# A change to a kernel

A Trainium2 kernel in Tile for eight cores. Each change is traced through the code before it is run; then its result is given, and at the end why.

## The reference

~~~python
import math
import jax, jax.numpy as jnp
from jax import lax
import numpy as np
D_MODEL = 2048
BATCH = 1
SEQ = 256
DEPTH = 1
N_META = 16
N_HEADS = 8
N_KV_HEADS = 2
HEAD_DIM = 128
ATTN_WIDTH = N_HEADS * HEAD_DIM
KV_WIDTH = N_KV_HEADS * HEAD_DIM
N_IDX_HEADS = 16
IDX_DIM = 64
TOPK_MAX = 256
CONV_WIDTH = D_MODEL // 2
CONV_K = 3
D_FF = 5632
ROPE_THETA = 500000.0
ROT_DIV = 4
Q_BLOCK = 128
EPS = 1e-6
kernel_name = "hybrid_dsa_shortconv_macaron_block"
SPLITS = [ATTN_WIDTH, KV_WIDTH, KV_WIDTH, N_IDX_HEADS * IDX_DIM, IDX_DIM, N_IDX_HEADS,
          CONV_WIDTH, CONV_WIDTH, CONV_WIDTH, D_MODEL, D_MODEL]
IN_COLS = int(sum(SPLITS))
SPLIT_POINTS = [int(v) for v in np.cumsum(SPLITS)[:-1]]
def rms_norm(x, g):
    xf = x.astype(jnp.float32)
    y = xf * lax.rsqrt(jnp.mean(xf * xf, axis=-1, keepdims=True) + EPS)
    return (y * g.astype(jnp.float32)).astype(x.dtype)
def swiglu(x, w_gate, w_up, w_down):
    return (jax.nn.silu(x @ w_gate) * (x @ w_up)) @ w_down
def rope_tables(n_pos, rot_dim):
    inv = ROPE_THETA ** (-jnp.arange(0, rot_dim, 2, dtype=jnp.float32) / rot_dim)
    ang = jnp.arange(n_pos, dtype=jnp.float32)[:, None] * inv[None, :]
    return jnp.cos(ang), jnp.sin(ang)
def partial_rope(x, cos, sin):
    half = cos.shape[-1]
    rot = 2 * half
    x1 = x[..., :half].astype(jnp.float32)
    x2 = x[..., half:rot].astype(jnp.float32)
    c = cos[None, :, None, :]
    s = sin[None, :, None, :]
    r1 = (x1 * c - x2 * s).astype(x.dtype)
    r2 = (x2 * c + x1 * s).astype(x.dtype)
    return jnp.concatenate([r1, r2, x[..., rot:]], axis=-1)
def causal_depthwise_conv(x, w, b):
    y = lax.conv_general_dilated(
        x, w[:, None, :].astype(x.dtype), window_strides=(1,),
        padding=[(CONV_K - 1, 0)], dimension_numbers=('NWC', 'WIO', 'NWC'),
        feature_group_count=x.shape[-1])
    return y + b.astype(x.dtype)
def dsa_sparse_attention(q, k, v, q_idx, k_idx, w_idx, k_sel):
    B, T = q.shape[0], q.shape[1]
    n_blk = -(-T // Q_BLOCK)
    Tp = n_blk * Q_BLOCK
    pad = Tp - T
    rep = N_HEADS // N_KV_HEADS
    def to_blocks(a):
        a = jnp.pad(a, [(0, 0), (0, pad)] + [(0, 0)] * (a.ndim - 2))
        return jnp.moveaxis(a.reshape((B, n_blk, Q_BLOCK) + a.shape[2:]), 1, 0)
    qpos = jnp.arange(Tp, dtype=jnp.int32).reshape(n_blk, Q_BLOCK)
    kpos = jnp.arange(T, dtype=jnp.int32)
    def block(args):
        qb, qib, wb, pb = args
        causal = kpos[None, :] <= pb[:, None]
        dots = jnp.einsum('bqhd,bsd->bqhs', qib, k_idx)
        isc = jnp.einsum('bqhs,bqh->bqs', jax.nn.relu(dots), wb).astype(jnp.float32)
        isc = jnp.where(causal[None], isc, -jnp.inf)
        _, sel = lax.top_k(isc, k_sel)
        valid = sel <= pb[None, :, None]
        ks = jax.vmap(lambda a, i: a[i])(k, sel)
        vs = jax.vmap(lambda a, i: a[i])(v, sel)
        qg = qb.reshape(B, Q_BLOCK, N_KV_HEADS, rep, HEAD_DIM)
        s = jnp.einsum('bqgrd,bqkgd->bqgrk', qg, ks).astype(jnp.float32) * (HEAD_DIM ** -0.5)
        s = jnp.where(valid[:, :, None, None, :], s, -jnp.inf)
        p = jax.nn.softmax(s, axis=-1).astype(vs.dtype)
        o = jnp.einsum('bqgrk,bqkgd->bqgrd', p, vs)
        return o.reshape(B, Q_BLOCK, ATTN_WIDTH)
    out = lax.map(block, (to_blocks(q), to_blocks(q_idx), to_blocks(w_idx), qpos))
    out = jnp.moveaxis(out, 0, 1).reshape(B, Tp, ATTN_WIDTH)[:, :T]
    return out
def setup_float32(seed: int = 0) -> dict:
    key = jax.random.key(0)
    ks = jax.random.split(key, 20)
    f32 = jnp.float32
    def w(k, shape, fan_in):
        return jax.random.normal(k, shape, f32) * (fan_in ** -0.5)
    def gain(k, shape):
        return 1.0 + 0.02 * jax.random.normal(k, shape, f32)
    L = DEPTH
    return {
        "x": jax.random.normal(ks[0], (BATCH, SEQ, D_MODEL), f32),
        "meta_tokens": jax.random.normal(ks[1], (N_META, D_MODEL), f32),
        "ffn1_norm_g": gain(ks[2], (L, D_MODEL)),
        "ffn1_w_gate": w(ks[3], (L, D_MODEL, D_FF), D_MODEL),
        "ffn1_w_up": w(ks[4], (L, D_MODEL, D_FF), D_MODEL),
        "ffn1_w_down": w(ks[5], (L, D_FF, D_MODEL), D_FF),
        "mix_norm_g": gain(ks[6], (L, D_MODEL)),
        "w_in": w(ks[7], (L, D_MODEL, IN_COLS), D_MODEL),
        "q_norm_g": gain(ks[8], (L, HEAD_DIM)),
        "k_norm_g": gain(ks[9], (L, HEAD_DIM)),
        "conv_w": w(ks[10], (L, CONV_K, CONV_WIDTH), CONV_K),
        "conv_b": 0.01 * jax.random.normal(ks[11], (L, CONV_WIDTH), f32),
        "w_attn_branch": w(ks[12], (L, ATTN_WIDTH, D_MODEL), ATTN_WIDTH),
        "w_conv_branch": w(ks[13], (L, CONV_WIDTH, D_MODEL), CONV_WIDTH),
        "w_out": w(ks[14], (L, D_MODEL, D_MODEL), D_MODEL),
        "ffn2_norm_g": gain(ks[15], (L, D_MODEL)),
        "ffn2_w_gate": w(ks[16], (L, D_MODEL, D_FF), D_MODEL),
        "ffn2_w_up": w(ks[17], (L, D_MODEL, D_FF), D_MODEL),
        "ffn2_w_down": w(ks[18], (L, D_FF, D_MODEL), D_FF),
    }
def reference_float32(x, meta_tokens, ffn1_norm_g, ffn1_w_gate, ffn1_w_up, ffn1_w_down,
              mix_norm_g, w_in, q_norm_g, k_norm_g, conv_w, conv_b,
              w_attn_branch, w_conv_branch, w_out,
              ffn2_norm_g, ffn2_w_gate, ffn2_w_up, ffn2_w_down):
    B, S, D = x.shape
    meta = jnp.broadcast_to(meta_tokens[None].astype(x.dtype), (B, N_META, D))
    h = jnp.concatenate([meta, x], axis=1)
    T = h.shape[1]
    k_sel = min(TOPK_MAX, S // 4)
    cos_a, sin_a = rope_tables(T, HEAD_DIM // ROT_DIV)
    cos_i, sin_i = rope_tables(T, IDX_DIM // ROT_DIV)
    for l in range(DEPTH):
        u = rms_norm(h, ffn1_norm_g[l])
        h = h + 0.5 * swiglu(u, ffn1_w_gate[l], ffn1_w_up[l], ffn1_w_down[l])
        u = rms_norm(h, mix_norm_g[l])
        z = u @ w_in[l]
        q, k, v, qi, ki, wi, xc, gate_b, gate_c, ga, gc = jnp.split(z, SPLIT_POINTS, axis=-1)
        q = partial_rope(rms_norm(q.reshape(B, T, N_HEADS, HEAD_DIM), q_norm_g[l]), cos_a, sin_a)
        k = partial_rope(rms_norm(k.reshape(B, T, N_KV_HEADS, HEAD_DIM), k_norm_g[l]), cos_a, sin_a)
        v = v.reshape(B, T, N_KV_HEADS, HEAD_DIM)
        qi = partial_rope(qi.reshape(B, T, N_IDX_HEADS, IDX_DIM), cos_i, sin_i)
        ki = partial_rope(ki.reshape(B, T, 1, IDX_DIM), cos_i, sin_i)[:, :, 0]
        y_attn = dsa_sparse_attention(q, k, v, qi, ki, wi, k_sel) @ w_attn_branch[l]
        y_conv = (gate_b * causal_depthwise_conv(gate_c * xc, conv_w[l], conv_b[l])) @ w_conv_branch[l]
        merged = jax.nn.sigmoid(ga) * y_attn + jax.nn.sigmoid(gc) * y_conv
        h = h + merged @ w_out[l]
        u = rms_norm(h, ffn2_norm_g[l])
        h = h + 0.5 * swiglu(u, ffn2_w_gate[l], ffn2_w_up[l], ffn2_w_down[l])
    return h[:, N_META:]
_drawn_inputs = setup_float32
def setup_float32(seed=0):
    import zlib
    import numpy as np
    out = dict(_drawn_inputs(seed))
    spreads = {}
    factors = {'ffn1_norm_g': 4.243,
     'q_norm_g': 84.061,
     'k_norm_g': 27.85,
     'conv_b': 48.138,
     'ffn2_norm_g': 7.819}
    for name, (base, spread) in spreads.items():
        noise = np.random.default_rng([zlib.crc32(name.encode()), seed]).standard_normal(out[name].shape)
        drawn = base * np.exp(spread * noise) if base else spread * noise
        out[name] = __import__('jax').numpy.asarray(drawn.astype(out[name].dtype))
    for name, factor in factors.items():
        out[name] = (out[name] * factor).astype(out[name].dtype)
    return out
def setup_inputs():
    return {k: jnp.asarray(v).astype(jnp.bfloat16) for k, v in setup_float32(0).items()}
def reference(**inputs):
    out = reference_float32(**{k: v.astype(jnp.float32) for k, v in inputs.items()})
    return jax.tree.map(lambda v: v.astype(jnp.bfloat16), out)
~~~

## The kernel

This version passes the check below. Parts that the changes do not touch are left out, as marked.

~~~python
import ml_dtypes
import numpy as np
import concourse.bass as bass
import concourse.tile as tile
from concourse import mybir
BF = mybir.dt.bfloat16
FH = mybir.dt.float16
F32 = mybir.dt.float32
EN = mybir.EngineType
RSQRT = mybir.ActivationFunctionType.Abs_reciprocal_sqrt
ACT = mybir.ActivationFunctionType
ALU = mybir.AluOpType
AX = mybir.AxisListType
ALLC = ("core_a", "core_b", "hbm")
T = 272
NM = 16
NT = 256
EPS = 1e-6
BIG = -1e30
SQ = 32768.0
REP = -3e38
def input_shard_spec():
# ... lines 23 to 37 left out
def _rope(rot_dim):
    inv = np.float32(500000.0) ** (-np.arange(0, rot_dim, 2, dtype=np.float32) / np.float32(rot_dim))
    ang = np.arange(T, dtype=np.float32)[:, None] * inv[None, :].astype(np.float32)
    return np.cos(ang).T, np.sin(ang).T
def _rope_block(dim, copies):
    c, s = _rope(dim // 4)
    half = c.shape[0]
    cos = np.ones((dim, T), np.float32)
    sin = np.zeros((dim, T), np.float32)
    rot = np.zeros((dim, dim), np.float32)
    cos[:half], cos[half : 2 * half] = c, c
    sin[:half], sin[half : 2 * half] = s, s
    for m in range(half):
        rot[m + half, m] = -1.0
        rot[m, m + half] = 1.0
    return np.tile(cos, (copies, 1)), np.tile(sin, (copies, 1)), np.kron(np.eye(copies, dtype=np.float32), rot)
def _tables():
# ... lines 55 to 63 left out
    for c in range(8):
# ... lines 65 to 73 left out
        pcf.append(np.tile(np.array([[kk, 1.0 - kk, EPS * (EPS * kk + 1.0 - kk), SQ * (EPS * kk + 1.0 - kk)]], np.float32), (128, 1)))
    bf = np.float16
    return common.astype(bf), np.concatenate(percore, 0).astype(bf), np.concatenate(pcf, 0)
def kernel(tc: tile.TileContext, ins: dict, outs: list) -> None:
# ... lines 78 to 80 left out
    CW, PW = common_np.shape[1], percore_np.shape[1]
# ... lines 82 to 85 left out
    SYNC = mybir.DependencyInfo(mybir.DependencyClass.Sync, mybir.DependencyReason.DATA)
    x = ins["x"][0, :, :]
    out = outs[0][0, :, :]
    w_in = ins["w_in"][0, :, :]
    pid_sp = nc.sync.partition_id()
    pid_dve = nc.vector.partition_id()
    with (
        tc.tile_pool(name="wts", bufs=1) as wp,
        tc.tile_pool(name="act", bufs=1) as ap_,
        tc.tile_pool(name="tmp", bufs=2) as tp,
        tc.psum_pool(name="psum", bufs=1) as pp,
        tc.manual_schedule(engines={EN.PE, EN.Activation, EN.DVE, EN.Pool}),
    ):
        def sb(shape, dt, name, tag=None):
            return ap_.tile(shape, dt, name=name, tag=tag or name)
        def tmp(shape, dt, name, tag=None, bufs=None):
            kw = {} if bufs is None else {"bufs": bufs}
            return tp.tile(shape, dt, name=name, tag=tag or name, **kw)
        def ps(name, dt=F32, bank=0):
            return pp.tile([128, 512 if dt == F32 else 1024], dt, name=name, tag=f"b{bank}")
        hist = []
        window = [6]
        def wdma(o, i, after=None):
            d = nc.sync.dma_start(out=o, in_=i)
            if len(hist) >= window[0]:
                tc.add_manual_dep(d.ins, hist[-window[0]].ins.name, SYNC, reason="weight stream window")
            if after is not None:
                tc.add_manual_dep(d.ins, after.ins.name, SYNC, reason="weight stream gate")
            hist.append(d)
            return d
        mm = nc.tensor.matmul
# ... lines 117 to 119 left out
        identb = sb([128, 128], BF, "identb")
# ... lines 121 to 135 left out
        def x_rest():
            nc.sync.dma_start(out=xa[:, 1024:2048], in_=x[0:128, 1024:2048])
            nc.sync.dma_start(out=xb[:, 1024:2048], in_=x[128:256, 1024:2048])
# ... lines 139 to 144 left out
        cosK, sinK, rotK, cmask = pct[:, 0:272], pct[:, 272:544], pct[:, 544:672], pct[:, 672:944]
        def small_loads():
            g.dma_start(out=vr[0:2, :], in_=ins["mix_norm_g"][0, :].rearrange("(k p) -> k p", p=128))
            g.dma_start(out=vr[2:4, :], in_=ins["ffn2_norm_g"][0, :].rearrange("(k p) -> k p", p=128))
            g.dma_start(out=vr[4:5, :], in_=ins["q_norm_g"][:, :])
            g.dma_start(out=vr[5:6, :], in_=ins["k_norm_g"][:, :])
            g.dma_start(out=vr[6:9, :], in_=ins["conv_w"][0, :, :])
            g.dma_start(out=vr[9:10, :], in_=ins["conv_b"][:, :])
            nc.sync.dma_start(out=xs_m[:], in_=ins["meta_tokens"][:, bass.ds(pid_sp * 256, 256)])
            nc.sync.dma_start(out=xs[:], in_=x[:, bass.ds(pid_sp * 256, 256)].rearrange("(a p) c -> p a c", p=128))
            nc.sync.dma_start(out=pct[:], in_=percore_d[bass.ds(pid_sp * 128, 128), :])
            nc.sync.dma_start(out=pcf[:], in_=pcf_d[bass.ds(pid_sp * 128, 128), :])
            nc.sync.dma_start(out=com[:], in_=common_d[:, :])
        def gu_a(f, atag, after=None, mid=None):
            ws = ins[f + "_w_gate"][0, :, :], ins[f + "_w_up"][0, :, :]
            wA = []
            for i in range(4):
                t = wp.tile([128, 4, 2, 256], BF, name=f"{f}A{i}", tag=f"{atag}{i}")
                for s, w in enumerate(ws):
                    wdma(t[:, :, s, :], w[i * 512 : (i + 1) * 512, 0:256].rearrange("(k p) c -> p k c", p=128), after)
                if i == 0 and mid is not None:
                    mid()
                wA.append(t)
            return wA
        def gu_b(f, i, after=None):
            ws = ins[f + "_w_gate"][0, :, :], ins[f + "_w_up"][0, :, :]
            t = wp.tile([128, 4, 2, 448], BF, name=f"{f}B{i}", tag=f"wB{i}")
            for s, w in enumerate(ws):
                for kk in range(2):
                    r0 = i * 512 + kk * 256
                    wdma(t[:, 2 * kk : 2 * kk + 2, s, :], w[r0 : r0 + 256, 256:704].rearrange("(k p) c -> p k c", p=128), after)
            return t
        def half_tile(f, wB):
            wC = ap_.tile([128, 16, 2, 64], BF, name=f"{f}C", tag="kv_all")
            for i in range(4):
                g.tensor_copy(wC[:, 4 * i : 4 * i + 4, :, :], wB[i][:, :, :, 384:448])
            return wC
# ... lines 182 to 185 left out
        for j in range(6):
            n = 128 if j < 5 else 64
            t = wp.tile([128, 2048], BF, name=f"wd1_{j}", tag=f"wd{j}")
            if n < 128:
                g.memset(t[n:128, :], 0.0)
            for c in range(0, 2048, 1024):
                wdma(t[0:n, c : c + 1024], ins["ffn1_w_down"][0, j * 128 : j * 128 + n, c : c + 1024])
            wd1.append(t)
        def win_tile(name, lo, width, tag, after=None):
            n = 16 * 128 // width
            ts = []
            for i in range(0, 16, n):
                t = wp.tile([128, n, width], BF, name=f"{name}{i}", tag=tag[len(ts)])
                for h in range(0, n, n // 2):
                    r0 = (i + h) * 128
                    wdma(t[:, h : h + n // 2, :], w_in[r0 : r0 + n * 64, bass.ds(lo, width)].rearrange("(k p) c -> p k c", p=128), after)
                ts.append(t)
            return lambda k, c0: ts[k // n][:, k % n, c0 : c0 + 128]
        w_kvt = wp.tile([128, 16, 128], BF, name="w_kv", tag="wi1")
        w_kv = lambda k, c0: w_kvt[:, k, :]
        hi4 = pid_sp >> 2
        kva = (1 - hi4) * (1024 + 128 * pid_sp) + hi4 * 2560
        kvb0 = kva + (1 - hi4) * 64
        kva = nc.s_assert_within(kva, 1024, 2560)
        kvb = nc.s_assert_within(kvb0, 1024, 2560)
        for s, lo in enumerate((kva, kvb)):
            wdma(w_kvt[:, :, s * 64 : (s + 1) * 64], w_in[:, bass.ds(lo, 64)].rearrange("(k p) c -> p k c", p=128))
        w_qi = win_tile("w_qi", 1536 + pid_sp * 128, 128, ["wi0"])
        w_wi = wp.tile([128, 16, 16], BF, name="w_wi")
        wdma(w_wi[:], w_in[:, 2624:2640].rearrange("(k p) c -> p k c", p=128))
        w_q = win_tile("w_q", pid_sp * 128, 128, ["wi2"])
        warm = sb([128, 512], BF, "warm", "kv_all")
# ... lines 218 to 238 left out
        def preload(f):
            nc.scalar.activation(dummy[:], epsc[0:1, :], f)
# ... lines 241 to 263 left out
        def groupA(k0):
            for k in range(k0, k0 + 2):
                for s in range(2):
                    for jj in range(2):
                        mm(pA[2 * jj + s][:, 0:T], w1A[k // 4][:, k % 4, s, jj * 128 : (jj + 1) * 128], xT[:, k, :], start=k == 0, stop=k == 15)
# ... lines 269 to 287 left out
        def swiglu(pg, pu, rg, ru, o, n, N):
            g1 = tmp([128, T], F32, "g1")
            u1 = tmp([128, T], F32, "u1")
            s1 = tmp([128, T], F32, "s1")
            nc.vector.tensor_tensor(g1[:n, :N], pg, rg, ALU.mult)
            nc.scalar.activation(s1[:n, :N], g1[:n, :N], ACT.Silu)
            nc.vector.tensor_tensor(u1[:n, :N], pu, ru, ALU.mult)
            nc.vector.tensor_tensor(o, s1[:n, :N], u1[:n, :N], ALU.mult)
        w1B_ = lambda k, s, c: w1B[k // 4][:, k % 4, s, c : c + 128]
        def gu1(name, bank, s, c):
            p_ = ps(name, bank=bank)
            for k in range(16):
                mm(p_[:, 0:T], w1B_(k, s, c), xT[:, k, :], start=k == 0, stop=k == 15)
            return p_
# ... lines 302 to 337 left out
        rotKg = sb([128, 128], FH, "rotKg")
        g.tensor_scalar(rotKg[:], rotK, gke[:], None, ALU.mult)
        cosAg = sb([128, NT], FH, "cosAg")
        g.tensor_scalar(cosAg[:], cosA, gqs[:], None, ALU.mult)
        cosKg = sb([128, T], FH, "cosKg")
        g.tensor_scalar(cosKg[:], cosK, gke[:], None, ALU.mult)
        id2 = sb([128, 128], FH, "id2")
        g.tensor_scalar(id2[:], ident, 2.0, None, ALU.mult)
        def keep_warm(n, bank):
            fb = ps("fill", bank=bank)
            for _ in range(n):
                mm(fb[:, 0:NT], ident, cosA, start=True, stop=True)
        rs_srcs = sb([128, 2, 8, T], FH, "rs_src", "xT")
        rs_src = [rs_srcs[:, j] for j in range(2)]
# ... lines 352 to 354 left out
        qi_in = sb([128, 8, 32], FH, "qi_in")
        q_in = sb([128, 8, 32], FH, "q_in")
        kv_all = sb([128, 8, T], FH, "kv_all")
        conv_all = sb([128, 8, NT], FH, "conv_all", "s4a")
        o_all = sb([128, 8, NT], FH, "o_all", "s4b")
# ... lines 360 to 362 left out
        with tc.collective(replica_groups=groups, shared_outs=so, sems=14) as cc:
            sems = list(cc.sems)
            def send(dst, src, repeat=None, rearrange=None):
                r = sems.pop()
                inc = cc.remote_dma_broadcast_einops(dst, src, remote_sem=r, repeat=repeat, rearrange=rearrange)
                cc.wait_inc(r, inc, acquire=[dst])
            AG, A2A = "R p f -> S p R f", "R p S f -> S p R f"
            TH = (slice(0, 144), slice(144, 272))
            def down_mm(j, S, pd, kts, c):
                m = 2 * S + j
                for kt in kts:
                    mm(pd[:, c], wd1[kt][:, m * 128 : (m + 1) * 128], hid[:, kt, c], start=kt == 0, stop=kt == 4)
            def down_out(j, S, pd, c, i):
                if i % 2:
                    f = nc.scalar.activation(rs_src[j][:, S, c], pd[:, c], ACT.Copy, scale=0.5)
                else:
                    f = nc.vector.tensor_scalar(rs_src[j][:, S, c], pd[:, c], 0.5, None, ALU.mult)
                return f
            dn = [3]
            def down(j, S, c=slice(0, T), i=1):
                pd = ps(f"pd{2 * S + j}_{c.start}", bank=(4, 0, 3, 1, 2)[dn[0] % 5])
                dn[0] += 1
                down_mm(j, S, pd, (0, 1, 2, 3, 5, 4), c)
                return down_out(j, S, pd, c, i)
            ssp = ps("ssp", bank=5)
            sqs, hgs = [], []
            def reduce_h1(j, h, bank):
                red = ps(f"red{j}{h}", bank=bank)
                cs = slice(j * 128, (j + 1) * 128)
                c = slice(0, T) if h is None else TH[h]
                if h != 1:
                    mm(red[:, 0:16], xs_m[:, cs], identb[0:16, 0:16], start=True, stop=False, skip_group_check=True)
                for a in range(2):
                    if h is None or h == a:
                        mm(red[:, 16 + 128 * a : 144 + 128 * a], xs[:, a, cs], identb[:], start=h == 1, stop=False, skip_group_check=True)
                for r in range(8):
                    mm(red[:, c], ident, rsr[j][:, r, c], start=False, stop=r == 7, skip_group_check=True)
                hg = tmp([128, T], FH, "hg")
                hgs.append(nc.scalar.activation(hg[:, c], red[:, c], ACT.Copy, scale=vT[:, 16 + j : 17 + j]))
                send(h1all[j][:, :, c], hg[:, c], repeat=AG)
                sq = sb([128, T], BF, f"sq{j}{h}")
                nc.scalar.activation(sq[:, c], red[:, c], ACT.Square)
                nc.vector.tensor_copy(h1f[:, j, c], red[:, c])
                sqs.append((sq, c))
            pds = [ps(f"pd{2 * S}", bank=(4, 0, 3)[S]) for S in range(3)]
            full = slice(0, T)
            for S in range(3):
# ... lines 410 to 413 left out
            for S in range(3, 8):
                down(0, S, full, S)
            send(rsr[0][:], rs_src[0], rearrange=A2A)
            after = down(1, 0, TH[0], 1)
            w_xc = win_tile("w_xc", 2640 + pid_sp * 128, 128, ["wi3"], after)
            for S in range(1, 8):
                down(1, S, TH[0], 1)
            send(rsr[1][:, :, TH[0]], rs_src[1][:, :, TH[0]], rearrange=A2A)
            for S in range(2):
                down(1, S, TH[1], S)
            reduce_h1(0, None, 6)
            for S in range(2, 8):
                down(1, S, TH[1], S)
            send(rsr[1][:, :, TH[1]], rs_src[1][:, :, TH[1]], rearrange=A2A)
            zt = {}
            plan = {}
            def zbank(bank, *items):
                first = True
                for name, N, t0, w, c0 in items:
                    o = 0 if first else 256
                    plan[name] = (bank, o, N, t0, w, c0, first)
                    zt[name] = bank[:, o : o + N]
                    first = False
            def project(name, js, Rs=range(8), hs=(None,)):
                bank, o, N, t0, w, c0, first = plan[name]
                for j in js:
                    for h in hs:
                        lo, hi = (t0, t0 + N) if h is None else (max(t0, TH[h].start), TH[h].stop)
                        for R in Rs:
                            f = mm(
                                bank[:, o + lo - t0 : o + hi - t0], w(2 * R + j, c0), h1all[j][:, R, lo:hi],
                                start=first and j == 0 and R == 0, stop=j == 1 and R == 7 and h != 0, skip_group_check=True,
                            )
                return f
            zbank(ps("z_kv", bank=1), ("kv", T, 0, w_kv, 0))
            zbank(ps("z_qi", bank=0), ("qi", NT, 16, w_qi, 0))
            zbank(ps("z_xc", bank=2), ("xc", 258, 14, w_xc, 0))
            after = hgs[0]
            w_gc = win_tile("w_gc", 4688 + pid_sp * 128, 128, ["wi4"], after)
            window[0] = 3
            w_ga = win_tile("w_ga", 5712 + pid_sp * 256, 256, ["wA0", "wA1"], after)
            zbank(ps("z_gc", bank=3), ("gc", 258, 14, w_gc, 0))
            zbank(ps("z_qga", bank=4), ("q", NT, 16, w_q, 0), ("ga0", NT, 16, w_ga, 0))
            h1owns = sb([128, 2, 8, 4, 32], FH, "h1own", "a4")
            h1own = [h1owns[:, j] for j in range(2)]
            def own_rows(j):
                src = h1all[j][:, :, bass.ds(pid_dve * 32 + 16, 32)]
                for rep in range(4):
                    nc.vector.tensor_copy(h1own[j][:, :, rep, :], src)
            for nm in ("kv", "qi"):
                project(nm, (0,))
            own_rows(0)
            reduce_h1(1, 0, 7)
            project("q", (0,))
            project("xc", (0,))
            reduce_h1(1, 1, 6)
            preload(RSQRT)
            project("gc", (0,))
            project("kv", (1,), hs=(0,))
            for i, (sq, c) in enumerate(sqs):
                mm(ssp[0:1, c], onesc[:], sq[:, c], start=i == 0, stop=i == 2, skip_group_check=True)
            ss = tmp([1, 2, T], BF, "ss")
            nc.vector.tensor_copy(ss[:, 0, :], ssp[0:1, 0:T])
            nc.vector.tensor_tensor(ss[:, 1, :], ssp[0:1, 0:T], ss[:, 0, :], ALU.subtract)
            send(ss_all[:], ss[:], repeat="R p a f -> S (R p) a f")
            project("qi", (1,), hs=(0,))
            project("q", (1,), hs=(0,))
            project("xc", (1,), hs=(0,))
            after = project("kv", (1,), range(1), hs=(1,))
            w_gb = win_tile("w_gb", 3664 + pid_sp * 128, 128, ["wi5"], after)
            project("kv", (1,), range(1, 8), hs=(1,))
            own_rows(1)
            Zk = sb([128, T], FH, "Zk")
            nc.vector.tensor_copy(Zk[:], zt["kv"])
            sqk = sb([128, T], BF, "sqk")
            nc.scalar.activation(sqk[:], Zk[:], ACT.Square)
            t1k = tmp([128, T], F32, "rt1", "g1")
            g.tensor_tensor(t1k[:], Zk[:], cosKg[:], ALU.mult)
            project("qi", (1,), hs=(1,))
            rp2 = ps("rp_k", bank=6)
            mm(rp2[:, 0:T], rotKg[:], Zk[:], start=True, stop=True)
            rp3 = ps("rp_k2", bank=5)
            mm(rp3[:, 0:T], onesK[:], sqk[:], start=True, stop=False)
            for a in range(2):
                mm(rp3[:, 0:T], coefK[:], ss_all[:, a, :], start=False, stop=a == 1)
            Zi = sb([128, NT], FH, "Zi")
            nc.scalar.copy(Zi[:], zt["qi"])
            t1i = tmp([128, T], F32, "rt1", "g1")
            g.tensor_tensor(t1i[:, :NT], Zi[:], cosI, ALU.mult)
            rp = ps("rp_i", bank=7)
            mm(rp[:, 0:NT], rotI, Zi[:], start=True, stop=True)
            project("q", (1,), hs=(1,))
            rk = tmp([128, T], F32, "rk", "s1")
            nc.scalar.activation(rk[:], rp3[:, 0:T], RSQRT, bias=pcf[:, 2:3], scale=1.0 / SQ)
            t2 = tmp([128, T], F32, "rt2", "u1")
            nc.vector.tensor_tensor(t2[:], rp2[:, 0:T], sinK, ALU.mult)
            nc.vector.tensor_tensor(t1k[:], t1k[:], t2[:], ALU.add)
            kv_s = sb([128, T], FH, "kv_s")
            nc.vector.tensor_tensor(kv_s[:], t1k[:], rk[:], ALU.mult)
            send(kv_all[:], kv_s[:], repeat=AG)
            t2 = tmp([128, T], F32, "rt2", "u1")
            nc.vector.tensor_tensor(t2[:, :NT], rp[:, 0:NT], sinI, ALU.mult)
            qi_s = sb([128, 8, 32], FH, "qi_s")
            qi_last = nc.vector.tensor_tensor(qi_s[:].rearrange("p a b -> p (a b)"), t1i[:, :NT], t2[:, :NT], ALU.add)
            send(qi_in[:], qi_s[:], rearrange=A2A)
            wps = ps("wps", bank=1)
# ... lines 520 to 524 left out
                w_sb[:], wps[:, 0:16].rearrange("p (g i q) -> p g i q", g=2, i=4),
                maskI.unsqueeze(1).unsqueeze(3).to_broadcast([128, 2, 4, 2]), ALU.mult,
            )
            wsel = sb([128, 2, 2], F32, "wsel")
            nc.vector.tensor_reduce(wsel[:], w_sb[:].rearrange("p g i q -> p g q i"), AX.X, ALU.add)
            after = qi_last
            window[0] = 5
            w_gv = win_tile("w_gv", 7760 + pid_sp * 256, 256, ["wA2", "wA3"], after)
            wcb = wp.tile([128, 8, 256], BF, name="wcb", tag="wd0")
            for h in range(2):
                wdma(wcb[:, 4 * h : 4 * h + 4, :], ins["w_conv_branch"][0, h * 512 : h * 512 + 512, :].rearrange("(k p) c -> p k c", p=128), after)
            wab = wp.tile([128, 8, 256], BF, name="wab", tag="wd1")
            for h in range(2):
                wdma(wab[:, 4 * h : 4 * h + 4, :], ins["w_attn_branch"][0, h * 512 : h * 512 + 512, :].rearrange("(k p) c -> p k c", p=128))
            wo = [wp.tile([128, 8, 256], BF, name=f"wo{i}", tag=f"wd{2 + i}") for i in range(2)]
            for i in range(2):
                for h in range(2):
                    r0 = i * 1024 + h * 512
                    wdma(wo[i][:, 4 * h : 4 * h + 4, :], ins["w_out"][0, r0 : r0 + 512, :].rearrange("(k p) c -> p k c", p=128))
            selw = sb([128, 4, 128], FH, "selw")
            for i in range(4):
                nc.vector.tensor_scalar(selw[:, i, :], sel, wsel[:, i // 2, i % 2 : i % 2 + 1], None, ALU.mult)
            Zq = sb([128, NT], FH, "Zq")
            nc.scalar.copy(Zq[:], zt["q"])
            sqq = sb([128, NT], BF, "sqq")
            nc.scalar.activation(sqq[:], Zq[:], ACT.Square)
            t1q = tmp([128, T], F32, "rt1", "g1")
            g.tensor_tensor(t1q[:, :NT], Zq[:], cosAg[:], ALU.mult)
            project("ga0", (0,), range(0, 5))
            rpq = ps("rp_q", bank=7)
            mm(rpq[:, 0:NT], rotAg[:], Zq[:], start=True, stop=True, skip_group_check=True)
            mm(rpq[:, NT : 2 * NT], ones128[:], sqq[:], start=False, stop=False, skip_group_check=True)
            for a in range(2):
                mm(rpq[:, NT : 2 * NT], epsq[:], ss_all[:, a, 16:T], start=False, stop=a == 1, skip_group_check=True)
            project("xc", (1,), hs=(1,))
            project("ga0", (0,), range(5, 8))
            rpqs = tmp([128, T], F32, "rpqs", "u1")
            nc.scalar.copy(rpqs[:, :NT], rpq[:, 0:NT])
            rq = tmp([128, T], F32, "rk", "s1")
            nc.scalar.activation(rq[:, :NT], rpq[:, NT : 2 * NT], RSQRT, bias=eps2[:], scale=1.0 / SQ)
            t2 = tmp([128, T], F32, "rt2", "u1")
            g.tensor_tensor(t2[:, :NT], rpqs[:, :NT], sinA, ALU.mult)
            g.tensor_tensor(t1q[:, :NT], t1q[:, :NT], t2[:, :NT], ALU.add)
            q_s = sb([128, 8, 32], FH, "q_s")
            g.tensor_tensor(q_s[:].rearrange("p a b -> p (a b)"), t1q[:, :NT], rq[:, :NT], ALU.mult)
            project("gc", (1,), range(0, 3))
            rls = []
            for i in range(4):
                gg, qq = i // 2, i % 2
                dp = ps(f"dots{i}", bank=(6, 1, 0, 5)[i])
                mm(dp[:, 0:T], qi_in[64 * qq : 64 * qq + 64, 4 * gg : 4 * gg + 4, :], kv_all[64 * qq : 64 * qq + 64, 4, :], start=True, stop=True)
                rl = sb([128, T], FH, f"rl{i}")
                if i % 2:
                    nc.scalar.activation(rl[:], dp[:, 0:T], ACT.Relu)
                else:
                    nc.vector.tensor_scalar(rl[:], dp[:, 0:T], 0.0, None, ALU.max)
                rls.append(rl)
            send(q_in[:], q_s[:], rearrange=A2A)
            project("gc", (1,), range(3, 8))
            iscp = ps("iscp", bank=7)
            for i in range(4):
                mm(iscp[:, 0:T], selw[:, i, :], rls[i][:], start=i == 0, stop=i == 3)
            mps = ps("mps", bank=6)
            for a in range(2):
                mm(mps[:, 0:T], ones8[:], ss_all[:, a, :], start=a == 0, stop=a == 1)
            r2 = sb([128, T], F32, "r2")
            nc.scalar.activation(r2[:], mps[:, 0:T], RSQRT, bias=epsc[:])
            r2q = sb([128, T], F32, "r2q")
            nc.scalar.activation(r2q[:], r2[:], ACT.Square)
            r2x = r2[:, 16:T]
            preload(ACT.Tanh)
            work = sb([128, T], F32, "work")
            nc.vector.scalar_tensor_tensor(work[:], cmask, BIG, iscp[:, 0:T], ALU.mult, ALU.add)
            for it in range(8):
                m8 = tmp([128, 8], F32, "m8")
                nc.vector.max(out=m8[:], in_=work[:])
                nc.vector.match_replace(out=work[:], in_to_replace=m8[:], in_values=work[:], imm_value=REP)
            mb = sb([128, T], F32, "mb")
            nc.vector.scalar_tensor_tensor(mb[:], work[:], -2e38, cmask, ALU.is_gt, ALU.max)
            project("ga0", (1,))
            zbank(ps("z_gab", bank=0), ("ga1", NT, 16, w_ga, 128), ("gb", NT, 16, w_gb, 0))
            project("ga1", (0, 1))
            sps = []
            for gg in range(2):
                sp_ = ps(f"sc{gg}", bank=6 + gg)
                mm(sp_[:, 0:T], q_in[:, 4 * gg : 4 * gg + 4, :], kv_all[:, gg, :], start=True, stop=True)
                sps.append(sp_)
            xcs = tmp([128, T], F32, "xcs", "g1")
            nc.scalar.copy(xcs[:, 0:258], zt["xc"])
            gcs = tmp([128, T], F32, "gcs", "g1")
            nc.scalar.copy(gcs[:, 0:258], zt["gc"])
            g.tensor_tensor(xcs[:, 0:258], xcs[:, 0:258], gcs[:, 0:258], ALU.mult)
            g.tensor_tensor(xcs[:, 0:258], xcs[:, 0:258], r2q[:, 14:T], ALU.mult)
            vsb = []
            for gg in range(2):
                vp = ps(f"vp{gg}", FH, bank=2 + gg)
                va = sb([128, 2, 128], FH, f"va{gg}")
                vb = sb([16, 128], FH, f"vb{gg}")
                for kt in range(3):
                    n = 128 if kt < 2 else 16
                    nc.tensor.transpose(vp[0:n, kt * 128 : (kt + 1) * 128], kv_all[:, 2 + gg, kt * 128 : kt * 128 + n], ident)
                nc.scalar.copy(va[:], vp[:, 0:256].rearrange("p (a b) -> p a b", a=2))
# ... lines 627 to 637 left out
            zms = {}
            def gate_in(nm):
                zc = tmp([128, T], F32, "zc")
                nc.scalar.copy(zc[:, 0:NT], zt[nm])
                zm = tmp([128, T], F32, "zm")
                g.tensor_tensor(zm[:, 0:NT], zc[:, 0:NT], r2x, ALU.mult)
                zms[nm] = zm
            def gate_out(nm):
                th = sb([128, NT], FH, f"th_{nm}")
                nc.scalar.activation(th[:], zms[nm][:, 0:NT], ACT.Tanh, scale=0.5)
                gates[nm] = th
            project("gb", (0, 1))
            cgs = tmp([128, T], F32, "cgs", "u1")
            nc.scalar.copy(cgs[:, 0:NT], zt["gb"])
            cg = tmp([128, T], F32, "cg", "s1")
            g.tensor_tensor(cg[:, 0:NT], cgs[:, 0:NT], r2x, ALU.mult)
            conv_s = sb([128, NT], FH, "conv_s")
            g.tensor_tensor(conv_s[:], cy[:, 0:NT], cg[:, 0:NT], ALU.mult)
            send(conv_all[:], conv_s[:], repeat=AG)
            gate_in("ga0")
            gate_in("ga1")
            zbank(ps("z_gv", bank=1), ("gv0", NT, 16, w_gv, 0), ("gv1", NT, 16, w_gv, 128))
            project("gv0", (0, 1))
            project("gv1", (0, 1))
            o_s = sb([128, 8, 32], FH, "o_s")
            Ps, smes, dgs = [], [], []
            for gg in range(2):
                sm = tmp([128, T], F32, "sm")
                nc.vector.scalar_tensor_tensor(sm[:], mb[:], BIG, sps[gg][:, 0:T], ALU.mult, ALU.add)
                nb = tmp([128, 1], F32, "nb")
                nc.vector.tensor_reduce(nb[:], sm[:], AX.X, ALU.max, negate=True)
                P = tmp([128, T], FH, "P")
                sme = tmp([128, 1], F32, "sme")
                nc.scalar.activation(P[:], sm[:], ACT.Exp, bias=nb[:], accum_out=sme[:])
                Ps.append(P)
                smes.append(sme)
            for gg in range(2):
                rs_ = tmp([128, 1], F32, "rs_")
                nc.vector.reciprocal(rs_[:], smes[gg][:])
                dg = tmp([128, 128], FH, "dgp")
                nc.vector.tensor_scalar(dg[:], ident, rs_[:], None, ALU.mult)
                dgs.append(dg)
            PTs = []
            tpb = ps("ptb", bank=4)
            for gg in range(2):
                tp_ = ps(f"ptp{gg}", bank=(5, 0)[gg])
                PTa = sb([128, 2, 128], FH, f"PTa{gg}")
                PTb = sb([16, 128], FH, f"PTb{gg}")
                for kt in range(3):
                    n = 128 if kt < 2 else 16
                    o_ = tp_[0:n, kt * 128 : (kt + 1) * 128] if kt < 2 else tpb[0:16, gg * 128 : gg * 128 + 128]
                    mm(o_, Ps[gg][:, kt * 128 : kt * 128 + n], dgs[gg][:], start=True, stop=True)
                nc.scalar.copy(PTa[:], tp_[:, 0:256].rearrange("p (a b) -> p a b", a=2))
                nc.vector.tensor_copy(PTb[:], tpb[0:16, gg * 128 : gg * 128 + 128])
                PTs.append((PTa, PTb))
            gate_out("ga0")
            gate_out("ga1")
            for gg in range(2):
# ... lines 696 to 718 left out
            def conv_mm(m):
                yp = ps(f"yc{m}", bank=2 + m)
                for h in range(8):
                    mm(yp[:, 0:NT], wcb[:, h, m * 128 : (m + 1) * 128], conv_all[:, h, :], start=h == 0, stop=h == 7)
                tv = tmp([128, T], F32, "tv", "zc")
                nc.scalar.copy(tv[:, 0:NT], yp[:, 0:NT])
                g.tensor_tensor(yc[:, m, :], gates[f"gv{m}"][:], tv[:, 0:NT], ALU.mult)
            for m in range(2):
                conv_mm(m)
            def attn_mm(m):
                yp = ps(f"ya{m}", bank=(5, 0)[m])
                for h in range(8):
                    mm(yp[:, 0:NT], wab[:, h, m * 128 : (m + 1) * 128], o_all[:, :, h * 32 : (h + 1) * 32], start=h == 0, stop=h == 7)
                t1_ = tmp([128, T], F32, "mt", "zc")
                nc.vector.scalar_tensor_tensor(t1_[:, 0:NT], gates[f"ga{m}"][:], 1.0, yp[:, 0:NT], ALU.add, ALU.mult)
                mg = tmp([128, NT], FH, "mg", "sq")
                f = nc.vector.tensor_tensor(mg[:], t1_[:, 0:NT], yc[:, m, :], ALU.add)
                send(mg_all[m][:], mg[:], repeat=AG)
                return f
# ... lines 738 to 742 left out
        hid2 = [wp.tile([128 if j < 5 else 64, 8, NT], FH, name=f"hid2_{j}", tag=f"wA{j}" if j < 4 else f"wi{j}") for j in range(6)]
# ... lines 744 to 746 left out
        with tc.collective(replica_groups=groups, shared_outs=so2, sems=12) as cc:
            sems = list(cc.sems)
            def send(dst, src, repeat=None, rearrange=None):
                r = sems.pop()
                inc = cc.remote_dma_broadcast_einops(dst, src, remote_sem=r, repeat=repeat, rearrange=rearrange)
                cc.wait_inc(r, inc, acquire=[dst])
# ... lines 753 to 761 left out
            for m in range(2):
                hg = tmp([128, NT], FH, "hg")
                hg_last = nc.vector.scalar_tensor_tensor(hg[:], wps_[m][:, 0:NT], hgn[:, m : m + 1], h1g[:, m, :], ALU.mult, ALU.add)
                send(h2all[m][:], hg[:], repeat=AG)
                nc.vector.scalar_tensor_tensor(h2f[:, m, :], wps_[m][:, 0:NT], 0.5, h1f[:, m, 16:T], ALU.mult, ALU.add)
                sq = tmp([128, NT], BF, "sq")
                nc.scalar.activation(sq[:], h2f[:, m, :], ACT.Square)
                mm(ssp2[0:1, 0:NT], onesc[:], sq[:], start=m == 0, stop=m == 1)
                g.tensor_copy(h2b[:, m, :], h2f[:, m, :])
            ss = tmp([1, 2, T], BF, "ss")
            nc.vector.tensor_copy(ss[:, 0, 0:NT], ssp2[0:1, 0:NT])
            nc.vector.tensor_tensor(ss[:, 1, 0:NT], ssp2[0:1, 0:NT], ss[:, 0, 0:NT], ALU.subtract)
            send(ss_all2[:, :, 0:NT], ss[:, :, 0:NT], repeat="R p a f -> S (R p) a f")
            w2B.extend(gu_b("ffn2", i, hg_last) for i in range(2, 4))
            wd2 = []
            wdr = ins["ffn2_w_down"][0, :, :].rearrange("(r f) c -> f r c", r=8)
            for j in range(6):
                n = 128 if j < 5 else 64
                t = wp.tile([n, 8, 256], BF, name=f"wd2_{j}", tag=f"wd{j}")
                for h in range(2):
                    wdma(t[:, 4 * h : 4 * h + 4, :], wdr[j * 128 : j * 128 + n, 4 * h : 4 * h + 4, :])
                wd2.append(t)
            w2C = half_tile("ffn2", w2B)
            banks = [ps(f"f2_{j}", bank=j) for j in range(6)]
            def gu2(jt, pieces):
                bank = banks[jt]
                for R in range(8):
                    for piece in pieces:
                        k = 2 * R + piece
                        rhs = h2all[piece][:, R, :]
                        st = piece == 0 and R == 0
                        en = piece == 1 and R == 7
                        if jt < 2:
                            wt = w2A[k // 4][:, k % 4, :, jt * 128 : (jt + 1) * 128]
                        elif jt < 5:
                            wt = w2B[k // 4][:, k % 4, :, (jt - 2) * 128 : (jt - 1) * 128]
                        else:
                            mm(bank[:, 0:NT], w2C[:, k, :, :], rhs, start=st, stop=en)
                            continue
                        mm(bank[:, 0:NT], wt[:, 0, :], rhs, start=st, stop=en, skip_group_check=True)
                        mm(bank[:, NT : 2 * NT], wt[:, 1, :], rhs, start=False, stop=en, skip_group_check=True)
            def gu2_out(jt):
                b = banks[jt]
                n = 128 if jt < 5 else 64
                hs = tmp([128, NT], FH, "hs", "hg")
                if jt < 5:
                    swiglu(b[:, 0:NT], b[:, NT : 2 * NT], r3[:], r3[:], hs[:], 128, NT)
                else:
                    swiglu(b[0:64, 0:NT], b[64:128, 0:NT], r3[0:64, :], r3[64:128, :], hs[0:64, :], 64, NT)
                send(hid2[jt][:], hs[0:n, :], repeat=AG)
# ... lines 812 to 825 left out
            for tt in range(2):
                ts_ = slice(tt * 128, (tt + 1) * 128)
                for h in range(1 + tt):
                    N = NT // (1 + tt)
# ... lines 830 to 843 left out
~~~

## The check

Each version is built for the chip and then run in the instruction-level simulator with its race detector on. The run must end, and the outputs must be finite and agree with the reference within bounds. A version can fail by a data race, a semaphore race, a deadlock, NaN or inf, wrong values, a read of memory that it has not written, or a refusal by the build. The simulator fills memory that was never written with NaN and refuses most reads of bytes that still belong to an earlier tile. Tile gives a tile its slot at its first write; tiles of one tag take their slots in the order in which the code first writes them, while other ready work may be reordered; a deadlock over slots is found when the kernel is built.

## Change 1, to the kernel above

~~~diff
--- before.py
+++ after.py
@@ -198,7 +198,8 @@
                 t = wp.tile([128, n, width], BF, name=f"{name}{i}", tag=tag[len(ts)])
                 for h in range(0, n, n // 2):
                     r0 = (i + h) * 128
-                    wdma(t[:, h : h + n // 2, :], w_in[r0 : r0 + n * 64, bass.ds(lo, width)].rearrange("(k p) c -> p k c", p=128), after)
+                    gate = after[2 * len(ts) + (h > 0)] if isinstance(after, list) else after
+                    wdma(t[:, h : h + n // 2, :], w_in[r0 : r0 + n * 64, bass.ds(lo, width)].rearrange("(k p) c -> p k c", p=128), gate)
                 ts.append(t)
             return lambda k, c0: ts[k // n][:, k % n, c0 : c0 + 128]
         w_kvt = wp.tile([128, 16, 128], BF, name="w_kv", tag="wi1")
@@ -341,6 +342,8 @@
         g.tensor_scalar(cosAg[:], cosA, gqs[:], None, ALU.mult)
         cosKg = sb([128, T], FH, "cosKg")
         g.tensor_scalar(cosKg[:], cosK, gke[:], None, ALU.mult)
+        bigI = sb([128, 128], BF, "bigI")
+        g.tensor_scalar(bigI[:], identb[:], BIG, None, ALU.mult)
         id2 = sb([128, 128], FH, "id2")
         g.tensor_scalar(id2[:], ident, 2.0, None, ALU.mult)
         def keep_warm(n, bank):
@@ -386,6 +389,7 @@
                 return down_out(j, S, pd, c, i)
             ssp = ps("ssp", bank=5)
             sqs, hgs = [], []
+            sq0, sq1 = (sb([128, T], BF, f"sq{j}") for j in range(2))
             def reduce_h1(j, h, bank):
                 red = ps(f"red{j}{h}", bank=bank)
                 cs = slice(j * 128, (j + 1) * 128)
@@ -400,7 +404,7 @@
                 hg = tmp([128, T], FH, "hg")
                 hgs.append(nc.scalar.activation(hg[:, c], red[:, c], ACT.Copy, scale=vT[:, 16 + j : 17 + j]))
                 send(h1all[j][:, :, c], hg[:, c], repeat=AG)
-                sq = sb([128, T], BF, f"sq{j}{h}")
+                sq = sq1 if j else sq0
                 nc.scalar.activation(sq[:, c], red[:, c], ACT.Square)
                 nc.vector.tensor_copy(h1f[:, j, c], red[:, c])
                 sqs.append((sq, c))
@@ -419,10 +423,8 @@
             for S in range(1, 8):
                 down(1, S, TH[0], 1)
             send(rsr[1][:, :, TH[0]], rs_src[1][:, :, TH[0]], rearrange=A2A)
-            for S in range(2):
-                down(1, S, TH[1], S)
             reduce_h1(0, None, 6)
-            for S in range(2, 8):
+            for S in range(8):
                 down(1, S, TH[1], S)
             send(rsr[1][:, :, TH[1]], rs_src[1][:, :, TH[1]], rearrange=A2A)
             zt = {}
@@ -448,43 +450,35 @@
             zbank(ps("z_kv", bank=1), ("kv", T, 0, w_kv, 0))
             zbank(ps("z_qi", bank=0), ("qi", NT, 16, w_qi, 0))
             zbank(ps("z_xc", bank=2), ("xc", 258, 14, w_xc, 0))
-            after = hgs[0]
-            w_gc = win_tile("w_gc", 4688 + pid_sp * 128, 128, ["wi4"], after)
-            window[0] = 3
-            w_ga = win_tile("w_ga", 5712 + pid_sp * 256, 256, ["wA0", "wA1"], after)
-            zbank(ps("z_gc", bank=3), ("gc", 258, 14, w_gc, 0))
-            zbank(ps("z_qga", bank=4), ("q", NT, 16, w_q, 0), ("ga0", NT, 16, w_ga, 0))
+            zbank(ps("z_q", bank=4), ("q", NT, 16, w_q, 0))
             h1owns = sb([128, 2, 8, 4, 32], FH, "h1own", "a4")
             h1own = [h1owns[:, j] for j in range(2)]
             def own_rows(j):
                 src = h1all[j][:, :, bass.ds(pid_dve * 32 + 16, 32)]
                 for rep in range(4):
                     nc.vector.tensor_copy(h1own[j][:, :, rep, :], src)
-            for nm in ("kv", "qi"):
-                project(nm, (0,))
-            own_rows(0)
             reduce_h1(1, 0, 7)
-            project("q", (0,))
-            project("xc", (0,))
+            project("kv", (0,))
             reduce_h1(1, 1, 6)
             preload(RSQRT)
-            project("gc", (0,))
-            project("kv", (1,), hs=(0,))
+            own_rows(0)
+            w_gc = win_tile("w_gc", 4688 + pid_sp * 128, 128, ["wi4"], [hgs[0], hgs[2]])
+            window[0] = 3
+            zbank(ps("z_gc", bank=3), ("gc", 258, 14, w_gc, 0))
+            project("qi", (0,))
+            project("q", (0,))
             for i, (sq, c) in enumerate(sqs):
                 mm(ssp[0:1, c], onesc[:], sq[:, c], start=i == 0, stop=i == 2, skip_group_check=True)
             ss = tmp([1, 2, T], BF, "ss")
             nc.vector.tensor_copy(ss[:, 0, :], ssp[0:1, 0:T])
             nc.vector.tensor_tensor(ss[:, 1, :], ssp[0:1, 0:T], ss[:, 0, :], ALU.subtract)
             send(ss_all[:], ss[:], repeat="R p a f -> S (R p) a f")
+            project("kv", (1,), hs=(0,))
             project("qi", (1,), hs=(0,))
-            project("q", (1,), hs=(0,))
-            project("xc", (1,), hs=(0,))
-            after = project("kv", (1,), range(1), hs=(1,))
-            w_gb = win_tile("w_gb", 3664 + pid_sp * 128, 128, ["wi5"], after)
-            project("kv", (1,), range(1, 8), hs=(1,))
-            own_rows(1)
+            project("kv", (1,), hs=(1,))
             Zk = sb([128, T], FH, "Zk")
             nc.vector.tensor_copy(Zk[:], zt["kv"])
+            own_rows(1)
             sqk = sb([128, T], BF, "sqk")
             nc.scalar.activation(sqk[:], Zk[:], ACT.Square)
             t1k = tmp([128, T], F32, "rt1", "g1")
@@ -502,7 +496,7 @@
             g.tensor_tensor(t1i[:, :NT], Zi[:], cosI, ALU.mult)
             rp = ps("rp_i", bank=7)
             mm(rp[:, 0:NT], rotI, Zi[:], start=True, stop=True)
-            project("q", (1,), hs=(1,))
+            project("q", (1,))
             rk = tmp([128, T], F32, "rk", "s1")
             nc.scalar.activation(rk[:], rp3[:, 0:T], RSQRT, bias=pcf[:, 2:3], scale=1.0 / SQ)
             t2 = tmp([128, T], F32, "rt2", "u1")
@@ -528,6 +522,8 @@
             wsel = sb([128, 2, 2], F32, "wsel")
             nc.vector.tensor_reduce(wsel[:], w_sb[:].rearrange("p g i q -> p g q i"), AX.X, ALU.add)
             after = qi_last
+            w_ga = win_tile("w_ga", 5712 + pid_sp * 256, 256, ["wA0", "wA1"], [hgs[2], hgs[2], after, after])
+            w_gb = win_tile("w_gb", 3664 + pid_sp * 128, 128, ["wi5"], after)
             window[0] = 5
             w_gv = win_tile("w_gv", 7760 + pid_sp * 256, 256, ["wA2", "wA3"], after)
             wcb = wp.tile([128, 8, 256], BF, name="wcb", tag="wd0")
@@ -550,14 +546,12 @@
             nc.scalar.activation(sqq[:], Zq[:], ACT.Square)
             t1q = tmp([128, T], F32, "rt1", "g1")
             g.tensor_tensor(t1q[:, :NT], Zq[:], cosAg[:], ALU.mult)
-            project("ga0", (0,), range(0, 5))
+            project("xc", (0,))
             rpq = ps("rp_q", bank=7)
             mm(rpq[:, 0:NT], rotAg[:], Zq[:], start=True, stop=True, skip_group_check=True)
             mm(rpq[:, NT : 2 * NT], ones128[:], sqq[:], start=False, stop=False, skip_group_check=True)
             for a in range(2):
                 mm(rpq[:, NT : 2 * NT], epsq[:], ss_all[:, a, 16:T], start=False, stop=a == 1, skip_group_check=True)
-            project("xc", (1,), hs=(1,))
-            project("ga0", (0,), range(5, 8))
             rpqs = tmp([128, T], F32, "rpqs", "u1")
             nc.scalar.copy(rpqs[:, :NT], rpq[:, 0:NT])
             rq = tmp([128, T], F32, "rk", "s1")
@@ -567,7 +561,7 @@
             g.tensor_tensor(t1q[:, :NT], t1q[:, :NT], t2[:, :NT], ALU.add)
             q_s = sb([128, 8, 32], FH, "q_s")
             g.tensor_tensor(q_s[:].rearrange("p a b -> p (a b)"), t1q[:, :NT], rq[:, :NT], ALU.mult)
-            project("gc", (1,), range(0, 3))
+            project("xc", (1,), range(0, 3))
             rls = []
             for i in range(4):
                 gg, qq = i // 2, i % 2
@@ -580,7 +574,7 @@
                     nc.vector.tensor_scalar(rl[:], dp[:, 0:T], 0.0, None, ALU.max)
                 rls.append(rl)
             send(q_in[:], q_s[:], rearrange=A2A)
-            project("gc", (1,), range(3, 8))
+            project("xc", (1,), range(3, 8))
             iscp = ps("iscp", bank=7)
             for i in range(4):
                 mm(iscp[:, 0:T], selw[:, i, :], rls[i][:], start=i == 0, stop=i == 3)
@@ -600,14 +594,17 @@
                 nc.vector.max(out=m8[:], in_=work[:])
                 nc.vector.match_replace(out=work[:], in_to_replace=m8[:], in_values=work[:], imm_value=REP)
             mb = sb([128, T], F32, "mb")
-            nc.vector.scalar_tensor_tensor(mb[:], work[:], -2e38, cmask, ALU.is_gt, ALU.max)
-            project("ga0", (1,))
+            nc.vector.tensor_scalar(mb[:], work[:], -2e38, BIG, ALU.is_gt, ALU.mult)
+            project("gc", (0, 1))
+            zbank(ps("z_ga", bank=1), ("ga0", NT, 16, w_ga, 0))
+            project("ga0", (0, 1))
             zbank(ps("z_gab", bank=0), ("ga1", NT, 16, w_ga, 128), ("gb", NT, 16, w_gb, 0))
             project("ga1", (0, 1))
             sps = []
             for gg in range(2):
                 sp_ = ps(f"sc{gg}", bank=6 + gg)
-                mm(sp_[:, 0:T], q_in[:, 4 * gg : 4 * gg + 4, :], kv_all[:, gg, :], start=True, stop=True)
+                mm(sp_[:, 0:T], q_in[:, 4 * gg : 4 * gg + 4, :], kv_all[:, gg, :], start=True, stop=False)
+                mm(sp_[:, 0:T], bigI[:], cmask, start=False, stop=True)
                 sps.append(sp_)
             xcs = tmp([128, T], F32, "xcs", "g1")
             nc.scalar.copy(xcs[:, 0:258], zt["xc"])
@@ -656,19 +653,18 @@
             send(conv_all[:], conv_s[:], repeat=AG)
             gate_in("ga0")
             gate_in("ga1")
-            zbank(ps("z_gv", bank=1), ("gv0", NT, 16, w_gv, 0), ("gv1", NT, 16, w_gv, 128))
+            zbank(ps("z_gv", bank=4), ("gv0", NT, 16, w_gv, 0), ("gv1", NT, 16, w_gv, 128))
             project("gv0", (0, 1))
             project("gv1", (0, 1))
             o_s = sb([128, 8, 32], FH, "o_s")
             Ps, smes, dgs = [], [], []
             for gg in range(2):
                 sm = tmp([128, T], F32, "sm")
-                nc.vector.scalar_tensor_tensor(sm[:], mb[:], BIG, sps[gg][:, 0:T], ALU.mult, ALU.add)
                 nb = tmp([128, 1], F32, "nb")
-                nc.vector.tensor_reduce(nb[:], sm[:], AX.X, ALU.max, negate=True)
+                nc.vector.tensor_tensor_reduce(sm[:], mb[:], sps[gg][:, 0:T], -1.0, 3e38, ALU.add, ALU.min, nb[:])
                 P = tmp([128, T], FH, "P")
                 sme = tmp([128, 1], F32, "sme")
-                nc.scalar.activation(P[:], sm[:], ACT.Exp, bias=nb[:], accum_out=sme[:])
+                nc.scalar.activation(P[:], sm[:], ACT.Exp, bias=nb[:], scale=-1.0, accum_out=sme[:])
                 Ps.append(P)
                 smes.append(sme)
             for gg in range(2):
@@ -678,7 +674,7 @@
                 nc.vector.tensor_scalar(dg[:], ident, rs_[:], None, ALU.mult)
                 dgs.append(dg)
             PTs = []
-            tpb = ps("ptb", bank=4)
+            tpb = ps("ptb", bank=1)
             for gg in range(2):
                 tp_ = ps(f"ptp{gg}", bank=(5, 0)[gg])
                 PTa = sb([128, 2, 128], FH, f"PTa{gg}")
@@ -766,6 +762,7 @@
                 nc.vector.scalar_tensor_tensor(h2f[:, m, :], wps_[m][:, 0:NT], 0.5, h1f[:, m, 16:T], ALU.mult, ALU.add)
                 sq = tmp([128, NT], BF, "sq")
                 nc.scalar.activation(sq[:], h2f[:, m, :], ACT.Square)
+                keep_warm(3 + 3 * m, 4)
                 mm(ssp2[0:1, 0:NT], onesc[:], sq[:], start=m == 0, stop=m == 1)
                 g.tensor_copy(h2b[:, m, :], h2f[:, m, :])
             ss = tmp([1, 2, T], BF, "ss")
@@ -782,6 +779,7 @@
                     wdma(t[:, 4 * h : 4 * h + 4, :], wdr[j * 128 : j * 128 + n, 4 * h : 4 * h + 4, :])
                 wd2.append(t)
             w2C = half_tile("ffn2", w2B)
+            keep_warm(6, 4)
             banks = [ps(f"f2_{j}", bank=j) for j in range(6)]
             def gu2(jt, pieces):
                 bank = banks[jt]
~~~

### Trace

**Step 1. Hunks in order.**
- `win_tile`: `after` may be a list, indexed `2 * len(ts) + (h > 0)`.
- `bigI`: new [128,128] bf16 tile, written on Pool from `identb`.
- `sq0`, `sq1` replace three `sq{j}{h}` tiles.
- `reduce_h1(0, None, 6)` moves before all eight TH[1] downs.
- Projections are reordered: `z_qga` splits into `z_q` (bank 4) and, later, `z_ga` (bank 1). `own_rows`, `w_gc`, `w_ga` and `w_gb` move.
- `q` j=1 becomes one call, `xc` takes the filler places, and `gc` and `ga0` run after the top-k.
- `mb` becomes a two-op `tensor_scalar`. The score bank gains a matmul `bigI`, `cmask`.
- `z_gv` moves to bank 4 and `ptb` to bank 1.
- The softmax uses `tensor_tensor_reduce` and `scale=-1.0`.
- `keep_warm` is added on bank 4 in the second collective, twice in the loop and once after `half_tile`.

**Step 2. Gate lists.** Does any index overrun? `w_gc` has width 128, so n=16, one tile, h=0 and 8: indices 0 and 1 of `[hgs[0], hgs[2]]`. `w_ga` has width 256, n=8, two tiles, h=0 and 4: indices 0,1 then 2,3 of a four-entry list. `hgs` holds entries for (0,None), (1,0), (1,1) once `reduce_h1(1, 1, 6)` is traced, and both uses come after that. `w_xc` still passes a single instruction. `after = qi_last` precedes `w_ga` and `w_gb`. The indices close.

**Step 3. Can the gated SP stream block its own gate?** `hgs[2]` needs `rsr[1]` TH[1], sent earlier. `qi_last` needs `w_qi`, `w_kv` and the tables, all loaded earlier. Until `qi_last`, PE uses kv, qi and q weights, none of them behind the new gates. The first `xc` and `gc` uses follow it, and `w_xc` is gated on a down from long before. The window edge of 3 points only backward in `hist`. Weight order stays gc, ga, gb, gv. No cycle arises.

**Step 4. The squares.** `sq0` is written over 0:272 and `sq1` over 0:144 and 144:272; the `ssp` matmuls read exactly `sq[:, c]`. i=0 starts over all columns, i=2 stops. Three 544-byte tiles become two, and `bigI` adds 256 bytes, so space does not grow. Closed by `sqs.append((sq, c))`.

**Step 5. Down banks around the moved reduce.** `dn` is 16 before TH[1]: banks 0,3,1,2,4,0,3,1 for S=0..7. `red0None` takes bank 6, outside this cycle. PE waits there for `rsr[0]`, whose send comes before on every core and needs none of the TH[1] downs. The order of sends is unchanged: rs0, rs1/TH0, h1all0, rs1/TH1, h1all1 halves, ss, kv, qi. `sems.pop()` therefore pairs as before and 14 still suffices.

**Step 6. Accumulation flags of the projections.** kv: j=0 over all 272 columns, start at R=0; j=1 h=0 covers 0:144, h=1 covers 144:272, stop on the last. qi: 16:144 and 144:272. q: j=0, then one full j=1 call. xc: j=0, then R 0..2 and 3..7 over 14:272. gc: (0, 1) at full width. ga0 was second in its bank with `first` False; it is now first, so its R=0, j=0 matmul starts. Every j=1 column is added once; the old separate xc halves are all removed. No term is lost or doubled.

**Step 7. Bank successions on in-order PE.** Does any new tile wait for a reader that PE itself delays?
- Bank 1: `z_kv` (read by `Zk`), `wps` (w_sb), `dots1` (Act Relu), `z_ga` (read by `gate_in("ga0")`), `ptb`. The gate copy is ahead of the softmax and needs only ga0.
- Bank 0: `z_qi`, `dots2`, `z_gab`, `ptp1`; the readers of `z_gab` (`cgs`, `gate_in("ga1")`) precede.
- Bank 4: `z_q` (read by `Zq`), then `z_gv`. `Zq` is far ahead.
- Banks 2 and 3: `z_xc` and `z_gc` are copied to `xcs` and `gcs`, needing only matmuls already issued before the `vp` transposes.
- Banks 6 and 7: `mps` and `iscp` are read by `r2` and `work` before the score matmuls.

The gv readers and any bank in the left-out attention lines cannot be seen; that remains a residual risk only.

**Step 8. Moved own_rows.** `own_rows(0)` now follows the DVE copies of both j=1 reductions; these wait on PE, which waits on `h1all[0]` for kv j=0 and on `rsr[1]`. Both were sent. `own_rows(1)` follows `Zk`, which needs complete `h1all[1]`. Both are written before `wps` is traced. No wait is circular.

**Step 9. The causal mask.** `mb` no longer carries `cmask`: are masked keys that the top 64 picked admitted? Early rows have few causal keys, so `work` for masked keys, -1e30, is picked and becomes REP, giving `mb`=0. The second matmul supplies the mask: `bigI`ᵀ @ `cmask` = -1e30·cmask at row p, since `bigI` is diagonal. Shapes: K=128, M=128, N=272 within one bank, start on the q·k matmul and stop on this one. An unselected causal key gets `mb`=BIG; an unselected masked one gets -2e30, finite in fp32. Selected causal keys get 0.

Does bf16 against fp16 operands pass? `project` multiplies bf16 weights with `h1all`, fed from fp16 `hg`. bf16 holds -1e30; fp16 could not, and `bigI` is BF. `identb` was already a PE operand in `reduce_h1`, and Pool touches only SBUF here. Closed.

**Step 10. The softmax rewrite.** With the argument order read as scale -1.0, initial 3e38, ops add and min: `sm` = -(mb+s), `nb` = min(sm) = -max(mb+s). Exp gets -sm + nb = (mb+s) - max, the intended value. Every row has a causal key, so the max is ordinary and masked terms are 0. `sme` is at least 1. `nb` is fp32 [128,1]; one input is in PSUM and one in SBUF, within the Trainium skill's PSUM rule of one PSUM tensor input for VectorE. The Trainium skill does not say how this instruction orders scale and reduction, so some risk remains.

**Step 11. keep_warm.** It writes `fill` with `ident` and `cosA`, long initialised, start and stop true, 256 columns; nobody reads it. Loop m=0 gives 3 matmuls, m=1 gives 6, then 6 more before `f2_4` takes bank 4. `z_gv` in bank 4 must be released by its gate copies, needed by `conv_mm` earlier. Were `ssp2` in bank 4, the m=1 fill would wait for a tile still open; its bank is in left-out lines. `ssp2` stays open across the loop, so this is the sharpest unseen point.

**Step 12. Weighing.** No printed line yields a fault. The riskiest new access is the removal of `cmask` from `mb`; `mm(sp_[:, 0:T], bigI[:], cmask, start=False, stop=True)` closes it. Residual risk lies in unseen bank choices (deadlock) and the reduce instruction's semantics. The forecast is a pass.

Verdict before the run: it passes the check (chance of passing: 77 in 100).

### Result

The version passed the check.

## Why change 1 passed

A near version gave wrong values:

~~~text
AssertionError: relative error 6.320452e-02 > 2e-2
assert 0.06320451787389744 < 0.02
~~~

From that version to this one:

~~~diff
--- before.py
+++ after.py
@@ -477,5 +477,4 @@
             project("qi", (1,), hs=(0,))
             project("kv", (1,), hs=(1,))
-            project("qi", (1,), hs=(1,))
             Zk = sb([128, T], FH, "Zk")
             nc.vector.tensor_copy(Zk[:], zt["kv"])
~~~

The easiest break was the reordered accumulation of the index queries in `z_qi`. `project` adds each call into its column range of the bank, and for `z_qi` only `start=first and j == 0 and R == 0` overwrites, so each (j, half) pair must be issued exactly once before the bank is read. That rule comes from the code; the Trainium skill supports it, since a matmul without the first flag adds where an earlier matmul set the written bit.

Here `project("qi", (0,))` covers j=0, `project("qi", (1,), hs=(0,))` covers 16:144, and the one remaining `project("qi", (1,), hs=(1,))`, after `t1k`, covers 144:272 before `nc.scalar.copy(Zi[:], zt["qi"])`.

The near version also issued that last call before `Zk`. Its eight extra matmuls (R 0 to 7) add the j=1 half of the contraction again for positions 144 to 271, 128 of the 256 queries. Those index queries become j=0 plus twice j=1, so index scores can rank keys differently. Everything stays finite, and the message `relative error 6.320452e-02 > 2e-2` fits: wrong values, no race or NaN. The message names no line, but the deleted call is the only difference between the two versions.

On a chip. No chip run of this version is shown, and a pass in the simulator leaves that open.

The trace in hindsight. Step 6 decided it: its count "Every j=1 column is added once" is the property the near version broke, and its qi ranges 16:144 and 144:272 recount correctly. Step 12 named the removal of `cmask` from `mb` as the riskiest access instead; that removal is sound. Step 10 read the argument order of `tensor_tensor_reduce` by guess; the pass supports that reading in the simulator only. Steps 7 and 11 left banks in unseen lines open, `ssp2` above all; the pass settles that the build found no slot deadlock.

To carry over. When accumulating matmul calls are moved between places, list each output's (contraction half, column range) pairs and check that each is issued exactly once between the starting matmul and the read of the bank; a call left at both places adds a finite error.
